# A change to a kernel

A Trainium2 kernel in raw Bass. Each change is traced through the code before it is run; then its result is given, and at the end why.

## The inputs

From the reference program:

~~~python
D_MODEL = 1024
BATCH = 1
SEQ = 1024
DEPTH = 1
DEC_BATCH = 1
DEC_SEQ = 32
PAST_LEN = 128
CHUNK = 64
D_MIX = D_MODEL
W_A = D_MIX // 2
W_B = D_MIX - W_A
LRU_BLOCKS = 8
LRU_BW = W_A // LRU_BLOCKS
CONV_W = 4
LRU_C = 8.0
H_B = 4
DK = W_B // H_B
DV = W_B // H_B
N_ADA = 6
PEER_HEADS = 8
N_KEYS = 128
N_EXPERTS = N_KEYS * N_KEYS
D_QUERY = 256
PEER_TOPK = 16
PEER_BLOCK = 128
EPS = 1e-6
OFF_XA = 0
OFF_GA = OFF_XA + W_A
OFF_Q = OFF_GA + W_A
OFF_K = OFF_Q + W_B
OFF_V = OFF_K + W_B
OFF_O = OFF_V + W_B
OFF_I = OFF_O + W_B
OFF_F = OFF_I + H_B
N_IN = OFF_F + H_B
kernel_name = 'hybrid_rglru_mlstm_peer_stream'
~~~

The reference program's inputs, by name, type and shape:

~~~text
x_prompt: float32 [1, 1024, 1024]
x_sample: float32 [1, 32, 1024]
c_prompt: float32 [1, 1024]
c_sample: float32 [1, 1024]
state_lru_h: float32 [1, 1, 512]
state_lru_conv: float32 [1, 1, 3, 512]
state_mlstm_C: float32 [1, 1, 4, 128, 128]
state_mlstm_n: float32 [1, 1, 4, 128]
state_mlstm_m: float32 [1, 1, 4]
norm1_w: float32 [1, 1024]
ada_w: float32 [1, 1024, 6144]
ada_b: float32 [1, 6144]
w_in: float32 [1, 1024, 3080]
b_in: float32 [1, 3080]
conv_w: float32 [1, 4, 512]
conv_b: float32 [1, 512]
lru_wr: float32 [1, 8, 64, 64]
lru_br: float32 [1, 512]
lru_wi: float32 [1, 8, 64, 64]
lru_bi: float32 [1, 512]
lru_lambda: float32 [1, 512]
mlstm_norm_w: float32 [1, 512]
w_out: float32 [1, 1024, 1024]
norm2_w: float32 [1, 1024]
peer_wq: float32 [1, 1024, 2048]
peer_k1: float32 [1, 128, 128]
peer_k2: float32 [1, 128, 128]
peer_u: float32 [1, 16384, 1024]
peer_v: float32 [1, 16384, 1024]
final_norm_w: float32 [1024]
~~~

## The kernel

This version passes the check below. Parts that the changes do not touch are left out, as marked.

~~~python
from contextlib import ExitStack
import concourse.bass as bass
from concourse import mybir
F32 = mybir.dt.float32
BF16 = mybir.dt.bfloat16
I32 = mybir.dt.int32
U32 = mybir.dt.uint32
ALU = mybir.AluOpType
ACT = mybir.ActivationFunctionType
AXX = mybir.AxisListType.X
P = 128
D = 1024
KD = D // P
SEQ, DEC = 1024, 32
T = SEQ + DEC
NT = SEQ // P + 1
W_A = W_B = 512
FT = W_A // P
CONV_W = 4
PAD = CONV_W - 1
LRU_C = 8.0
H_B = 4
DK = P
N_IN = 2 * W_A + 4 * W_B + 2 * H_B
HEADS, TOPK = 8, 16
GROUPS = P // DEC
TOPK_S = TOPK // GROUPS
TILE_SLOTS = HEADS * TOPK
RING = 8
# ... lines 30 to 35 stand in the diff
LG = UL // 3
NEG = -1.0e30
NEG_MAX = -3.0e38
# ... lines 39 to 44 left out
OUTS = [(1, SEQ, D), (1, DEC, D), (1, 1, W_A), (1, 1, PAD, W_A), (1, 1, H_B, DK, DK), (1, 1, H_B, DK),
        (1, 1, H_B), (1, 1, W_A), (1, 1, PAD, W_A), (1, 1, H_B, DK, DK), (1, 1, H_B, DK), (1, 1, H_B)]
# ... lines 47 to 50 left out
def build(nc, A, outs):
    with ExitStack() as ctx:
        def sb(name, shape, dt=F32):
            return ctx.enter_context(nc.sbuf_tensor(name, shape, dt))
        def sem(name):
            return ctx.enter_context(nc.semaphore(name))
        mod_dram = nc.dram_tensor("mod_dram", (2, 6 * D), F32, kind="Internal").ap()
        x1_dram = nc.dram_tensor("x1_dram", (T, D), F32, kind="Internal").ap()
        r_hT = sb("r_hT", [P, KD * T])
        r_qk = sb("r_qk", [P, NT * D])
        r_vo = sb("r_vo", [P, NT * (4 * 129 + 512)])
        r_yT = sb("r_yT", [P, KD * T])
        r_w = sb("r_w", [P, 12288])
        r_wq = sb("r_wq", [P, 4 * 516])
        ident = sb("ident", [P, P])
        ones = sb("ones", [P, P])
        mask = sb("mask", [P, P])
        seleye = sb("seleye", [H_B, H_B, P])
        r_wr = sb("r_wr", [P, 2 * FT * P])
        wrd, wid = (r_wr[:, i * FT * P:(i + 1) * FT * P].rearrange("p (f n) -> p f n", f=FT) for i in range(2))
        kTt = sb("kTt", [P, 2, P])
        pos16 = sb("pos16", [P, TOPK])
        prm = sb("prm", [P, 552])
        gidx = sb("gidx", [P, HEADS * TOPK], I32)
        gate = sb("gate", [P, HEADS * TOPK])
        mixc = sb("mixc", [P, 32])
# ... lines 77 to 84 stand in the diff
        kT = r_qk[:, 4 * T:8 * T].rearrange("p (h t) -> p h t", h=H_B)
        yT = r_yT[:, :].rearrange("p (k t) -> p k t", k=KD)
        lru = [r_vo[:, i * XL:(i + 1) * XL] for i in range(8)] + [r_yT[:, 4 * T + i * XL:4 * T + (i + 1) * XL] for i in range(3)]
        xpad, ga, uu = lru[0:2], lru[2:4], lru[4:6]
        rr, ii, aa, dd, pp = lru[6], lru[7], lru[8], lru[9], lru[10]
        wv = r_w[:, 4096:8192].rearrange("p (k n) -> p k n", k=KD)
        wo = r_w[:, 8192:12288].rearrange("p (k n) -> p k n", k=KD)
        vext = r_vo[:, 0:NT * 516].rearrange("p (t h e) -> p t h e", t=NT, h=H_B)
        og = r_vo[:, NT * 516:NT * 1028].rearrange("p (t n) -> p t n", t=NT)
        ra = [r_yT[0:8, (4 + i) * T:(5 + i) * T] for i in range(4)]
# ... lines 95 to 104 left out
        wout = r_w[:, 4096:12288].rearrange("p (k n) -> p k n", k=KD)
# ... lines 106 to 110 left out
        wqs = [wq_half[h // 4][:, h % 4] for h in range(HEADS)]
# ... lines 112 to 129 left out
        qrt, qrs, nsv0, psm, prs, fss, frs = (work(1) for _ in range(7))
        dots = mixc[:, 0:RING]
        sq, kd, gd, th, wc = (mixc[:, RING + 2 * i:RING + 2 * i + 2] for i in range(5))
        gidx_t = gidx[:, :].rearrange("p (h j) -> p h j", h=HEADS)
        gate_t = gate[:, :].rearrange("p (h j) -> p h j", h=HEADS)
        g2b, fwb = r_wr[:, :], r_vo[:, 8192:8192 + D]
        g2s = h2[0:DEC, 0, :]
        fdump = udump[0]
        at = [0]
        def col(n):
# ... lines 140 to 165 stand in the diff
        wcd = col(36).rearrange("p (c h) -> p c h", c=NT)
        wcb = col(36).rearrange("p (c h) -> p c h", c=NT)
        den = col(4)
        rden = col(4)
        epsc = col(1)
        sel32 = col(DEC)
        ssq2 = col(NT)
        rstd2 = col(NT)
        assert at[0] <= 552, at[0]
        ra2 = sb("colsx", [P, NT * 12])
# ... lines 176 to 189 stand in the diff
        w_ld = [sem(f"w_ld{i}") for i in range(12)]
        vo_ld, wout_ld = [sem("v_ld"), sem("o_ld")], sem("wout_ld")
        z_mm, z_ev, lg_mm, lg_ev = (sem(n) for n in ("z_mm", "z_ev", "lg_mm", "lg_ev"))
        conv_done, rg_ready, lru_ac, lru_d3, lru_d4a, lru_bx, lru_scan, lru_y = (sem(n) for n in (
            "conv_done", "rg_ready", "lru_ac", "lru_d3", "lru_d4a", "lru_bx", "lru_scan", "lru_y"))
        lam_abs, lam_exp, c8_ready = sem("lam_abs"), sem("lam_exp"), sem("c8_ready")
        f_ld, f_abs, f_exp, row_ready, row_exp, row_tr, col_ready = (sem(n) for n in (
            "f_ld", "f_abs", "f_exp", "row_ready", "row_exp", "row_tr", "col_ready"))
        v_ones, og_ready = sem("v_ones"), sem("og_ready")
        st_ld = sem("st_ld")
        negm_ready, k_tr, kw_ready, s_mm, d_mm, d_exp, p_ready, c_mm, c_upd, n_mm, i_mm, n_ev, nd_done, h_ready, h_sq = (
            sem(n) for n in ("negm_ready", "k_tr", "kw_ready", "s_mm", "d_mm", "d_exp", "p_ready", "c_mm", "c_upd",
                             "n_mm", "i_mm", "n_ev", "nd_done", "h_ready", "h_sq"))
        h_rt, y_ready, y_tr, y_ev = sem("h_rt"), sem("y_ready"), sem("y_tr"), sem("y_ev")
        bc_ld, a2_ready = sem("bc_ld"), sem("a2_ready")
        xr_ld = [sem(f"xr_ld{i}") for i in range(4)]
        x1_st = [sem(f"x1_st{i}") for i in range(4)]
# ... lines 207 to 213 stand in the diff
            "q_mm", "q_sb", "q_rt", "r_mm", "r_cp", "p_in", "p_exp", "idx_ready"))
        wq_ld = [sem(f"wq_ld{h}") for h in range(HEADS)]
        e_ld = [sem(f"e_ld{j}") for j in range(RING)]
        dot_done, dg_ready, v_free, acc_free = (sem(n) for n in ("dot_done", "dg_ready", "v_free", "acc_free"))
        route_step, gate_step, w_step, fin_step = sem("route_step"), sem("gate_step"), sem("w_step"), sem("fin_step")
        g2_ld, x1_ld, f_var, f_rt, y_out, y_st = (sem(n) for n in (
# ... lines 220 to 226 stand in the diff
            def mark(self, ins):
                self.n += 1
                ins.then_inc(self.s, 1)
            def need(self):
                self.eng.wait_ge(self.s, self.base + self.n)
            def link(self, ins):
                self.mark(ins)
                self.need()
        def number(t, h):
            return t * HEADS + h
# ... lines 237 to 255 left out
        def ahead(t, h, r, rn):
            if h < HEADS - 2:
                return t, h + 2, r
            return (t + 1, h + 2 - HEADS, rn) if rn else (None, None, None)
# ... lines 260 to 264 left out
        def blk(b):
            return b[:-1], int(b[-1]), (zcol[b[:-1]] + int(b[-1]))
        def col_view(a, n):
# ... lines 268 to 305 stand in the diff
                    sp.wait_ge(h2_ready, t - 3)
                sp.dma_start(xr[0:rows(t), t % 4, :], xs[t]).then_inc(xr_ld[t % 4], 16)
# ... lines 308 to 314 stand in the diff
                sp.wait_ge(x1_st[s], 16 * (3 if s == 0 else 2))
            x1_t = x1_dram[0:SEQ].rearrange("(t p) d -> t p d", p=P)
            y_t = outs[0][0].rearrange("(t p) d -> t p d", p=P)
            def finish(t, r, src, dst):
                sp.dma_start(x1s[0:r], src).then_inc(x1_ld, 16)
                sp.wait_ge(y_out, t + 1)
                sp.dma_start(dst, h2[0:r, t, :]).then_inc(y_st, 16)
            finish(0, P, x1_t[0], y_t[0])
            sp.wait_ge(y_st, 16)
            with sp.Fori(1, NT - 2) as t:
                finish(t, P, x1_t[t], y_t[t])
            sp.dma_start(g2s, mod_dram[1, 5 * D:6 * D].partition_broadcast(DEC)).then_inc(g2_ld, 16)
            finish(NT - 2, P, x1_t[NT - 2], y_t[NT - 2])
            finish(NT - 1, DEC, x1_dram[SEQ:T], outs[1][0])
            sp.wait_ge(y_st, 16 * NT)
# ... lines 330 to 337 stand in the diff
            ch.link(nc.gpsimd.affine_select(out=mask[:, :], in_=mask[:, :], compare_op=ALU.is_ge, fill=NEG, base=0,
                                            pattern=[[1, P]], channel_multiplier=-1))
            ch.link(nc.gpsimd.affine_select(out=seleye[:, :, :], in_=seleye[:, :, :], compare_op=ALU.not_equal, fill=1.0,
# ... lines 341 to 377 stand in the diff
            for n in range(2):
                pool.dma_start(bvo[n], A["b_in"][:, 2048 + n * W_B:2048 + (n + 1) * W_B]).then_inc(bvo_ld, 16)
            pool.dma_start(cst[:, 2, :, 0:DK], A["state_mlstm_C"][0, 0].rearrange("h k v -> k h v")).then_inc(st_ld, 16)
            pool.dma_start(cst[:, 2, :, DK:DK + 1], A["state_mlstm_n"][0, 0].rearrange("h (k j) -> k h j", j=1),
                           allow_slow_non_contiguous=True).then_inc(st_ld, 16)
            def store(dst, src):
                n_out[0] += 16
                pool.dma_start(dst, src, allow_slow_non_contiguous=True).then_inc(out_st, 16)
            pool.wait_ge(lru_y, 2 * FT)
            for s in range(2):
                store(outs[2 + 5 * s][0, 0].rearrange("(f p) -> p f", p=P), hl[:, s, :])
                for f in range(FT):
# ... lines 390 to 398 left out
            for dst, c in ((g1b, 2), (sh2b, 3), (a2b, 4)):
                for s in range(2):
                    n = P if s == 0 else DEC
                    pool.dma_start(dst[0:n, s, :], mod_dram[s, c * D:(c + 1) * D].partition_broadcast(n)).then_inc(bc_ld, 16)
            pool.dma_start(n2b, A["norm2_w"][0].partition_broadcast(P)).then_inc(bc_ld, 16)
# ... lines 404 to 407 left out
            table = A["peer_uv"]
            def tile(t, p, r, rn):
                for h in range(HEADS):
# ... lines 411 to 416 left out
                            .then_inc(e_ld[place(t, h, j)], 16)
            each_tile(pool, tile)
            pool.wait_ge(out_st, n_out[0])
# ... lines 420 to 442 stand in the diff
                for j in range(2):
                    if t >= 2:
                        pe.wait_ge((x_evd, x_eva)[j], t - 1)
                    for k in range(4):
                        m = nc.tensor.transpose(ps[:, 2 + 2 * (t % 2) + j, k * P:k * P + r],
                                                xin[0:r, t, (4 * j + k) * P:(4 * j + k + 1) * P], ident[0:r, 0:r])
                    m.then_inc(x_tr, 1)
            for b in range(6, 12):
                ada_block(b)
            pe.wait_ge(mod_ev, 12)
# ... lines 453 to 455 left out
            def z_bank():
                u = unit[0]
                unit[0] += 1
                if u >= 4:
# ... lines 460 to 473 stand in the diff
                                pe.wait_ge(lg_ev, gunit[0] - 3)
                            nc.tensor.matmul(ps[:, 4 + gunit[0] % 4, 0:LG], w[:, f, :], uu[f % 2][:, g * LG:(g + 1) * LG],
# ... lines 476 to 478 left out
                pe.wait_ge(w_ld[nblk % 12], 16 * (nblk // 12 + 1))
                for g in range(3):
                    bank = z_bank()
                    for k in range(KD):
                        m = nc.tensor.matmul(ps[:, bank, 0:ZG], wblk[:, nblk % 12, k, :], hT[:, k, g * ZG:(g + 1) * ZG],
# ... lines 484 to 489 stand in the diff
                    m = nc.tensor.matmul(ps[0:8, bank, 0:ZG], wif[:, k, :], hT[:, k, g * ZG:(g + 1) * ZG],
                                         start=k == 0, stop=k == KD - 1)
                m.then_inc(z_mm, 1)
            pe.wait_ge(bvo_ld, 32)
            for t in range(NT):
                r = rows(t)
                for n, w in enumerate((wv, wo)):
                    bank = z_bank()
                    if t == 0:
                        pe.wait_ge(vo_ld[n], 16)
                    for k in range(KD):
# ... lines 501 to 510 left out
            nc.tensor.matmul(ps[:, 4, 128:164], ones[0:H_B, :], wcd[0:H_B], start=True, stop=True).then_inc(row_tr, 1)
            pe.wait_ge(z_ev, 51 + 2 * NT)
            pe.wait_ge(col_ready, 2)
            def front(t):
# ... lines 515 to 523 left out
                dst = ps[0:r, 1, :].rearrange("p (h t) -> p h t", h=H_B)[:, :, 0:r]
# ... lines 525 to 527 left out
                nc.tensor.matmul(dst, ones[0:H_B, 0:r], negm[:, t % 2, :, 0:r], start=False, stop=True).then_inc(d_mm, 1)
# ... lines 529 to 538 left out
            def back(t):
# ... lines 540 to 551 left out
                src = t % 2 if t < NT - 1 else 2
# ... lines 553 to 572 left out
            pe.wait_ge(wout_ld, 16)
# ... lines 574 to 595 left out
            def query(t, h, p, r):
# ... lines 597 to 599 left out
                if isinstance(t, int) and t == 0:
                    pe.wait_ge(wq_ld[h], 16)
# ... lines 602 to 606 left out
            def scores(m, r):
# ... lines 608 to 610 left out
                for c in range(2):
                    nc.tensor.matmul(ps[0:r, 5, c * P:(c + 1) * P], qts[:, c, 0:r], kTt[:, c, :], start=True, stop=True)
                for c in range(2):
                    mm = nc.tensor.matmul(ps[0:r, 6, 0:1], qsq[:, c, 0:r], ones[:, 0:1], start=c == 0, stop=c == 1)
                mm.then_inc(r_mm, 1)
            def mix(t, h, p, r, j):
# ... lines 617 to 619 left out
                row = ring[place(t, h, j)]
                for c in range(2):
# ... lines 622 to 627 stand in the diff
            for h in range(2):
                query(0, h, 0, P)
                scores(h, P)
            def tile(t, p, r, rn):
                k = slots(r)
                for h in range(HEADS):
# ... lines 634 to 647 left out
        def _(act):
            ch = Chain(act, act_step)
# ... lines 650 to 658 stand in the diff
            for t in range(NT):
                r = rows(t)
                if t:
                    act.wait_ge(x_sq, t)
# ... lines 663 to 670 stand in the diff
                act.wait_ge(x_tr, 2 * t + 2)
# ... lines 672 to 678 stand in the diff
            act.wait_ge(c8_ready, 1)
            unit = 0
            def evac_z(b):
                nonlocal unit
                kind, j, cb = blk(b)
                if kind == "xa":
                    dst, off = xpad[j % 2], PAD
                    if j >= 2:
                        act.wait_ge(conv_done, j - 1)
                elif kind == "ga":
                    dst, off = ga[j % 2], 0
                    if j >= 2:
                        act.wait_ge(lru_y, 2 * (j - 1))
                else:
                    dst, off = (qT if kind == "q" else kT)[:, j, :], 0
                gap = PAD if kind in ("xa", "ga") else 0
                scale, bias = (DK ** -0.5, binq[:, j:j + 1]) if kind == "q" else (1.0, binT[:, cb:cb + 1])
                for g in range(3):
# ... lines 697 to 700 left out
                    if n < ZG:
                        m = nc.scalar.activation(dst[:, off + SEQ + gap:off + gap + T], ps[:, unit % 4, n:ZG], ACT.Identity,
                                                 scale=scale, bias=bias)
                    m.then_inc(z_ev, 1)
                    unit += 1
            def gates(f):
                if f:
                    act.wait_ge(lru_scan, f)
                for w, (dst, bias) in enumerate(((rr, nbr), (ii, nbi))):
                    for g in range(3):
                        v = f * 6 + w * 3 + g
                        act.wait_ge(lg_mm, v + 1)
                        nc.scalar.activation(dst[:, g * LG:(g + 1) * LG], ps[:, 4 + v % 4, 0:LG], ACT.Exp, scale=-1.0,
                                             bias=bias[:, f:f + 1]).then_inc(lg_ev, 1)
            def decays(f):
# ... lines 716 to 719 left out
                nc.scalar.activation(rr[:, 0:UL], rr[:, 0:UL], ACT.Tanh, scale=c8[:, f:f + 1]).then_inc(lru_ac, 1)
            def roots(f):
                act.wait_ge(lru_d3, f + 1)
                nc.scalar.activation(pp[:, 0:UL], pp[:, 0:UL], ACT.Exp, scale=-GELU_S).then_inc(lru_d4a, 1)
# ... lines 724 to 732 left out
            act.wait_ge(lru_y, 2 * FT)
            for g in range(3):
                act.wait_ge(z_mm, unit + 1)
                nc.scalar.activation(zif[:, g * ZG:(g + 1) * ZG], ps[0:8, unit % 4, 0:ZG], ACT.Identity,
                                     bias=bif[0:8]).then_inc(z_ev, 1)
                unit += 1
            def evac_vo(t):
# ... lines 740 to 742 left out
                nc.scalar.activation(vext[0:r, t, :, 0:DK], ps[0:r, unit % 4, :].rearrange("p (h e) -> p h e", h=H_B),
                                     ACT.Copy).then_inc(z_ev, 1)
                act.wait_ge(z_mm, unit + 2)
                nc.scalar.activation(og[0:r, t, :], ps[0:r, (unit + 1) % 4, :], ACT.Exp, scale=-1.0).then_inc(z_ev, 1)
                unit += 2
            for t in range(NT):
                evac_vo(t)
                if t == 2:
                    act.wait_ge(f_abs, 1)
                    nc.scalar.activation(nmr, wst, ACT.Exp, scale=-1.0).then_inc(f_exp, 1)
# ... lines 753 to 757 left out
            for t in range(NT):
# ... lines 759 to 778 left out
                for h in range(H_B):
                    if t or h:
                        act.wait_ge(h_sq, 4 * t + h)
                    m = nc.scalar.activation(kwj[0:r], hh[0:r, t, h * P:(h + 1) * P], ACT.Square,
                                             accum_out=ssqh[0:r, 4 * t + h:4 * t + h + 1]).then_inc(h_sq, 1)
            act.wait_ge(h_rt, 1)
            nc.scalar.activation(ssqh, ssqh, ACT.Sqrt).then_inc(h_rt, 1)
            for t in range(NT):
                r = rows(t)
                act.wait_ge(y_tr, t + 1)
                nc.scalar.activation(yT[:, 4:8, t * P:t * P + r],
                                     ps[:, t % 2, :].rearrange("p (j t) -> p j t", j=4)[:, :, 0:r], ACT.Copy).then_inc(y_ev, 1)
            for t in range(NT):
# ... lines 792 to 795 left out
                nc.scalar.activation(sq2[0:r], xr[0:r, t % 4, :], ACT.Square, accum_out=ssq2[0:r, t:t + 1]).then_inc(x1_sq, 1)
# ... lines 797 to 802 left out
            def turned(t, j, p, r):
                act.wait_ge(h2_tr, t * 2 + (j + 1))
                nc.scalar.activation(h2T[:, p, 4 * j:4 * j + 4, 0:r],
                                     ps[:, 7, :].rearrange("p (k t) -> p k t", k=4)[:, :, 0:r],
                                     ACT.Copy).then_inc(h2_ev, 1)
# ... lines 808 to 813 left out
            def norm(m, r):
                act.wait_ge(r_mm, m + 2)
                act.wait_ge(r_cp, m + 1)
                nc.scalar.activation(qrt[0:r], ps[0:r, 6, 0:1], ACT.Sqrt, scale=1.0 / DQ, bias=epsc[0:r]).then_inc(q_rt, 1)
# ... lines 818 to 822 left out
            def weight(t, h, r, j):
# ... lines 824 to 831 left out
                wch.link(nc.scalar.activation(wc[:, i:i + 1], th[:, i:i + 1], ACT.Identity, scale=gd[:, i:i + 1],
                                              bias=gd[:, i:i + 1]))
                assert wch.n == K_W
                act.wait_ge(v_free, s + 5)
                nc.scalar.activation(diag[:, j % 4, 0:r], (ident if r == P else sel32)[:, 0:r], ACT.Copy,
                                     scale=wc[:, i:i + 1]).then_inc(dg_ready, 1)
# ... lines 838 to 848 left out
            def tile(t, p, r, rn):
                k = slots(r)
                for h in range(HEADS):
                    ta, ha, ra = ahead(t, h, r, rn)
                    for j in range(k):
# ... lines 854 to 856 left out
                        if j == 1 and (h < HEADS - 1 or rn):
                            softmax(number(t, h) + 1, r if h < HEADS - 1 else rn)
# ... lines 859 to 867 left out
        def _(dve):
            V = nc.vector
# ... lines 870 to 883 stand in the diff
            link(V.reciprocal(rstd1, ssq))
# ... lines 885 to 894 stand in the diff
                    link(m)
            dve.wait_ge(mul1_ready, 1)
            for t in range(NT):
                r, s = rows(t), stream(t)
# ... lines 899 to 905 stand in the diff
                link(V.tensor_scalar(w, y, 2.0, None, ALU.add))
                link(V.reciprocal(w, w))
# ... lines 908 to 910 left out
                for c in reversed(LOG1P[:-1]):
                    link(V.scalar_tensor_tensor(p, p, c, w, ALU.add, ALU.mult))
                link(V.scalar_tensor_tensor(p, p, 1.0, y, ALU.add, ALU.mult))
                link(V.tensor_scalar(p, p, 2.0, None, ALU.mult))
            dve.wait_ge(lam_exp, 1)
            log1p(lt1, lt2, c8)
            link(V.tensor_scalar(lt1, lam, -1.0, 0.0, ALU.mult, ALU.max))
            link(V.tensor_tensor(c8, c8, lt1, ALU.add))
            link(V.tensor_scalar(c8, c8, LRU_C, None, ALU.mult))
            link(V.tensor_scalar(nc8, c8, -1.0, None, ALU.mult))
# ... lines 921 to 929 stand in the diff
                link(V.memset(ga[i][:, SEQ:SEQ + PAD], 0.0))
            V.tensor_scalar(binq, binT[:, 8:12], DK ** -0.5, None, ALU.mult).then_inc(c8_ready, 1)
            def conv(f):
                x, u = xpad[f % 2], uu[f % 2][:, 0:UL]
                link(V.tensor_copy(x[:, PAD + SEQ:2 * PAD + SEQ], cv0[:, f, :]))
                dve.wait_ge(z_ev, 3 * (zblocks.index(f"xa{f}") + 1))
                link(V.tensor_scalar(u, x[:, 0:UL], convw[:, 0, f:f + 1], convb[:, f:f + 1], ALU.mult, ALU.add))
                for k in range(1, CONV_W):
                    link(V.scalar_tensor_tensor(u, x[:, k:k + UL], convw[:, k, f:f + 1], u, ALU.mult, ALU.add))
                link(V.tensor_copy(cvn[:, 0, f, :], x[:, SEQ:SEQ + PAD]))
# ... lines 940 to 960 left out
            def outer(f):
# ... lines 962 to 970 left out
                link(V.tensor_tensor_scan(u[:, 0:SEQ], a[:, 0:SEQ], i[:, 0:SEQ], 0.0, ALU.mult, ALU.add))
                V.tensor_tensor_scan(u[:, s0:UL], a[:, s0:UL], i[:, s0:UL], h0T[:, f:f + 1], ALU.mult, ALU.add).then_inc(lru_scan, 1)
                dve.wait_ge(lru_scan, f + 1)
                link(V.tensor_copy(hl[:, 0, f:f + 1], u[:, SEQ - 1:SEQ]))
                link(V.tensor_copy(hl[:, 1, f:f + 1], u[:, UL - 1:UL]))
                V.tensor_tensor(yT[:, f, 0:SEQ], u[:, 0:SEQ], p[:, 0:SEQ], ALU.mult).then_inc(lru_y, 1)
# ... lines 977 to 984 stand in the diff
                if f + 1 < FT:
                    conv(f + 1)
# ... lines 987 to 1010 left out
            V.tensor_tensor(wcr[0:H_B], mprev[0:H_B], mlast[0:H_B], ALU.subtract).then_inc(row_ready, 1)
# ... lines 1012 to 1028 left out
            def front(t):
# ... lines 1030 to 1032 left out
                V.scalar_tensor_tensor(negm[:, t % 2, :, 0:r], mro[:, c].unsqueeze(1).broadcast_to([H_B, H_B, r]), -1.0,
                                       seleye[:, :, 0:r], ALU.mult, ALU.mult).then_inc(negm_ready, 1)
# ... lines 1035 to 1045 left out
            def carry(t):
                src, dst = (t % 2, (t + 1) % 2) if t < NT - 1 else (2, 3)
# ... lines 1048 to 1086 left out
            V.tensor_scalar(ssqh, ssqh, 1.0 / DK, EPS, ALU.mult, ALU.add).then_inc(h_rt, 1)
# ... lines 1088 to 1102 left out
            for t in range(NT):
# ... lines 1104 to 1109 left out
                V.tensor_tensor(x, x, h2[0:r, t, :], ALU.add).then_inc(x1_ready, 1)
                dve.wait_ge(x1_sq, t + 1)
                V.tensor_scalar(rstd2[0:r, t:t + 1], ssq2[0:r, t:t + 1], 1.0 / D, EPS, ALU.mult, ALU.add).then_inc(x1_rt, 1)
# ... lines 1113 to 1115 left out
                V.tensor_tensor(h2[0:r, t, :], h2[0:r, t, :], sh2b[0:r, s, :], ALU.add).then_inc(h2_ready, 1)
# ... lines 1117 to 1127 left out
            half = [slice(c * TOPK, (c + 1) * TOPK) for c in range(2)]
            lo = [slice(c * TOPK, c * TOPK + 8) for c in range(2)]
            hi = [slice(c * TOPK + 8, c * TOPK + 16) for c in range(2)]
            def parts(r):
# ... lines 1132 to 1239 left out
            def final_square(t, r):
# ... lines 1241 to 1243 left out
                V.tensor_scalar(frs[0:r], fss[0:r], 1.0 / D, EPS, ALU.mult, ALU.add).then_inc(f_var, 1)
# ... lines 1245 to 1328 left out
def kernel(**inputs):
    import numpy as _np
    import concourse.bacc as _bacc
    from concourse.bass_utils import run_bass_kernel_spmd as _run
    nc = _bacc.Bacc("TRN2", target_bir_lowering=False, num_devices=1)
    arrays, A = {}, {}
# ... lines 1335 to 1340 stand in the diff
        A[name] = nc.dram_tensor(f"in_{name}", a.shape, mybir.dt.from_np(a.dtype), kind="ExternalInput").ap()
    outs = [nc.dram_tensor(f"out_{i}", s, F32, kind="ExternalOutput").ap() for i, s in enumerate(OUTS)]
    build(nc, A, outs)
    r = _run(nc, [arrays], core_ids=[0])
    return tuple(r.results[0][f"out_{i}"] for i in range(len(OUTS)))
~~~

## The check

Each version is built for the chip and then run in the instruction-level simulator with its race detector on. The run must end, and the outputs must be finite and agree with the reference within bounds. A version can fail by a data race, a semaphore race, a deadlock, NaN or inf, wrong values, a read of memory that it has not written, or a refusal by the build. The simulator fills memory that was never written with NaN and refuses most reads of bytes that still belong to an earlier tile.

## Change 1, to the kernel above

~~~diff
--- before.py
+++ after.py
@@ -30,6 +30,7 @@
 N_SLOTS = (NT - 1) * TILE_SLOTS + HEADS * TOPK_S
 DQ = 256
 EPS = 1e-6
+N_PRM = 162
 ZG = T // 3
 XL = PAD + SEQ + PAD + DEC
 UL = XL - PAD
@@ -77,8 +78,8 @@
         hT = r_hT[:, :].rearrange("p (k t) -> p k t", k=KD)
         xin = r_vo[:, 0:NT * D].rearrange("p (t d) -> p t d", t=NT)
         ada = r_w[:, :].rearrange("p (s k n) -> p s k n", s=3, k=KD)
-        abias = r_yT[0:1, 0:1536].rearrange("p (s n) -> p s n", s=3)
-        modrow = r_yT[0:2, 1536:2560].rearrange("p (s n) -> p s n", s=2)
+        abias = r_qk[0:2, 0:6 * D].rearrange("p (b n) -> p b n", b=12)
+        modrow = r_yT[0:2, 0:2048].rearrange("p (s n) -> p s n", s=4)
         sq_junk = r_yT[:, 2560:3584]
         wblk = r_w[:, :].rearrange("p (s k n) -> p s k n", s=12, k=KD)
         qT = r_qk[:, 0:4 * T].rearrange("p (h t) -> p h t", h=H_B)
@@ -140,26 +141,28 @@
             at[0] += n
             return prm[:, at[0] - n:at[0]]
         cT = col(16).rearrange("p (s k) -> p s k", s=2)
+        n1T = col(8)
+        binT = col(16)
+        bif = col(1)
+        convw = col(16).rearrange("p (k f) -> p k f", k=CONV_W)
+        convb, nbr, nbi, lam = (col(4) for _ in range(4))
+        h0T = col(4)
+        cv0 = col(12).rearrange("p (f r) -> p f r", f=FT)
+        mprev = col(NT)
+        wif = col(64).rearrange("p (k n) -> p k n", k=KD)
+        assert at[0] == N_PRM
         ce = col(16).rearrange("p (s k) -> p s k", s=2)
         csil = col(16).rearrange("p (s k) -> p s k", s=2)
-        n1T = col(8)
-        modT = col(32).rearrange("p (a s k) -> p a s k", a=2, s=2)
+        modT = col(32).rearrange("p (a k s) -> p a k s", a=2, s=2)
         mul1 = col(16).rearrange("p (s k) -> p s k", s=2)
-        binT = col(16)
         binq = col(4)
-        bif = col(1)
-        convw = col(16).rearrange("p (k f) -> p k f", k=CONV_W)
-        convb, nbr, nbi, lam, lt1, lt2, c8, nc8 = (col(4) for _ in range(8))
-        h0T = col(4)
-        cv0 = col(12).rearrange("p (f r) -> p f r", f=FT)
+        lt1, lt2, c8, nc8 = (col(4) for _ in range(4))
         hl = col(8).rearrange("p (s f) -> p s f", s=2)
         cvn = col(24).rearrange("p (s f r) -> p s f r", s=2, f=FT)
-        wif = col(64).rearrange("p (k n) -> p k n", k=KD)
         ssq = col(NT)
         rstd1 = col(NT)
         ssqh = col(36)
         rsth = col(36)
-        mprev = col(NT)
         mend = col(2)
         mlast = col(NT)
         wcr = col(NT)
@@ -176,14 +179,14 @@
         colT = ra2[:, :].rearrange("p (t a h) -> p t a h", t=NT, a=3)
         nwb = r_qk[:, 8 * T:8 * T + W_B]
         bvo = [r_wr[0:1, i * W_B:(i + 1) * W_B] for i in range(2)]
-        kts = r_yT[:, 3584:3840]
         kwj = r_hT[:, 8200:8328]
         sq2 = r_vo[:, 7168:8192]
         ps = ctx.enter_context(nc.psum_tensor("ps", [P, 8, 512], F32))
-        ld_c, ld_prm, ld_x, ld_modT = sem("ld_c"), sem("ld_prm"), sem("ld_x"), sem("ld_modT")
+        ld_prm, ld_ab, ld_wri, ld_nw, ld_x, mod_tr = (sem(n) for n in (
+            "ld_prm", "ld_ab", "ld_wri", "ld_nw", "ld_x", "mod_tr"))
         ada_ld = [sem(f"ada_ld{i}") for i in range(3)]
         ada_mm, mod_ev = sem("ada_mm"), sem("mod_ev")
-        mod_st = [sem(f"mod_st{i}") for i in range(2)]
+        mod_st = [sem(f"mod_st{i}") for i in range(4)]
         c_exp, c_silu = sem("c_exp"), sem("c_silu")
         consts, x_sq, x_rt, x_sc, x_tr, x_evd, x_eva, mul1_ready = (sem(n) for n in (
             "consts", "x_sq", "x_rt", "x_sc", "x_tr", "x_evd", "x_eva", "mul1_ready"))
@@ -207,7 +210,7 @@
         o_mm, x1_ready, x1_sq, x1_rt, h2_ready, h2_tr, h2_ev = (sem(n) for n in (
             "o_mm", "x1_ready", "x1_sq", "x1_rt", "h2_ready", "h2_tr", "h2_ev"))
         rep_done = sem("rep_done")
-        kt_ld, kt_tr, kt_ready = sem("kt_ld"), sem("kt_tr"), sem("kt_ready")
+        kt_ld = sem("kt_ld")
         dve_step, act_step, pool_step = sem("dve_step"), sem("act_step"), sem("pool_step")
         out_st, bvo_ld = sem("out_st"), sem("bvo_ld")
         q_mm, q_sb, q_rt, r_mm, r_cp, p_in, p_exp, idx_ready = (sem(n) for n in (
@@ -220,7 +223,7 @@
             "g2_ld", "x1_ld", "f_var", "f_rt", "y_out", "y_st"))
         pool_turn, pe_turn, dve_turn = sem("pool_turn"), sem("pe_turn"), sem("dve_turn")
         N_STATE_STORES = 2 * (1 + FT + 1 + 2)
-        n_out, n_prm = [0], [0]
+        n_out = [0]
         class Chain:
             def __init__(self, eng, s):
                 self.eng, self.s, self.n, self.base = eng, s, 0, 0
@@ -268,38 +271,31 @@
             return a.rearrange("(j p) -> p j", p=P)
         @block.sync
         def _(sp):
-            sp.dma_start(cT[:, 0, :], A["c_prompt"].rearrange("a (k p) -> p (a k)", p=P),
-                         allow_slow_non_contiguous=True).then_inc(ld_c, 16)
-            sp.dma_start(cT[:, 1, :], A["c_sample"].rearrange("a (k p) -> p (a k)", p=P),
-                         allow_slow_non_contiguous=True).then_inc(ld_c, 16)
-            ada_v = A["ada_w"][0].rearrange("(k p) n -> p k n", p=P)
+            sp.dma_start(prm[:, 0:N_PRM], A["params"]).then_inc(ld_prm, 16)
             for b in range(12):
                 if b >= 3:
                     sp.wait_ge(ada_mm, b - 2)
-                sp.dma_start(ada[:, b % 3], ada_v[:, :, b * 512:(b + 1) * 512]).then_inc(ada_ld[b % 3], 16)
-                sp.dma_start(abias[:, b % 3, :], A["ada_b"][:, b * 512:(b + 1) * 512]).then_inc(ada_ld[b % 3], 16)
-            win_v = A["w_in"][0].rearrange("(k p) n -> p k n", p=P)
+                sp.dma_start(ada[:, b % 3], A["ada_w"][b].rearrange("p (k n) -> p k n", k=KD)).then_inc(ada_ld[b % 3], 16)
+                if b == 0:
+                    sp.dma_start(abias, A["ada_b"][0].rearrange("(b n) -> b n", b=12).partition_broadcast(2)).then_inc(ld_ab, 16)
             for i, b in enumerate(zblocks):
                 if i < 12:
                     sp.wait_ge(ada_mm, 10 + i // 4)
                 else:
                     sp.wait_ge(z_mm, 3 * (i - 11))
-                c = blk(b)[2] * P
-                sp.dma_start(wblk[:, i % 12], win_v[:, :, c:c + P]).then_inc(w_ld[i % 12], 16)
+                sp.dma_start(wblk[:, i % 12], A["w_lin"][blk(b)[2]].rearrange("p (k n) -> p k n", k=KD)).then_inc(w_ld[i % 12], 16)
             for n, dst in enumerate((wv, wo)):
                 sp.wait_ge(z_mm, 3 * (8 + 4 * n))
-                c = 2 * W_A + (2 + n) * W_B
-                sp.dma_start(dst, win_v[:, :, c:c + W_B]).then_inc(vo_ld[n], 16)
+                sp.dma_start(dst, A["w_vo"][n].rearrange("p (k n) -> p k n", k=KD)).then_inc(vo_ld[n], 16)
             sp.wait_ge(z_mm, 51 + 2 * NT)
-            sp.dma_start(wout, A["w_out"][0].rearrange("(k p) n -> p k n", p=P)).then_inc(wout_ld, 16)
+            sp.dma_start(wout, A["w_out"].rearrange("p (k n) -> p k n", k=KD)).then_inc(wout_ld, 16)
             sp.wait_ge(col_ready, 2)
-            wq_v = A["peer_wq"][0].rearrange("(k p) (h n) -> p k h n", p=P, h=HEADS)
             xs = [A["x_prompt"][0, t * P:(t + 1) * P, :] for t in range(NT - 1)] + [A["x_sample"][0]]
             for t in range(NT):
                 if t == 4:
                     sp.wait_ge(y_ev, NT)
                     for h in range(4):
-                        sp.dma_start(wqs[h], wq_v[:, :, h, :]).then_inc(wq_ld[h], 16)
+                        sp.dma_start(wqs[h], A["peer_wq"][h].rearrange("p (k n) -> p k n", k=KD)).then_inc(wq_ld[h], 16)
                 if t >= 4:
                     sp.wait_ge(x1_st[t % 4], 16 * (t // 4))
                     sp.wait_ge(x1_sq, t - 3)
@@ -308,7 +304,7 @@
             sp.wait_ge(h2_ready, NT)
             sp.wait_ge(x1_sq, NT)
             for h in range(4, HEADS):
-                sp.dma_start(wqs[h], wq_v[:, :, h, :]).then_inc(wq_ld[h], 16)
+                sp.dma_start(wqs[h], A["peer_wq"][h].rearrange("p (k n) -> p k n", k=KD)).then_inc(wq_ld[h], 16)
             sp.dma_start(g2b, mod_dram[0, 5 * D:6 * D].partition_broadcast(P)).then_inc(g2_ld, 16)
             sp.dma_start(fwb, A["final_norm_w"].partition_broadcast(P)).then_inc(g2_ld, 16)
             for s in range(4):
@@ -330,8 +326,7 @@
         @block.gpsimd
         def _(pool):
             ch = Chain(pool, pool_step)
-            for m, v in ((ident[:, :], 0.0), (mask[:, :], 0.0), (seleye[:, :, :], 0.0), (wrd[:, :, :], 0.0),
-                         (wid[:, :, :], 0.0), (ones[:, :], 1.0), (ssq, 1.0), (ssqh, 1.0), (ssq2, 1.0)):
+            for m, v in ((ident[:, :], 0.0), (mask[:, :], 0.0), (seleye[:, :, :], 0.0), (ones[:, :], 1.0), (ssq, 1.0), (ssqh, 1.0), (ssq2, 1.0)):
                 ch.link(nc.gpsimd.memset(m, v))
             ch.link(nc.gpsimd.affine_select(out=ident[:, :], in_=ident[:, :], compare_op=ALU.not_equal, fill=1.0, base=0,
                                             pattern=[[-1, P]], channel_multiplier=1))
@@ -341,37 +336,14 @@
                                             base=0, pattern=[[-1, H_B], [0, P]], channel_multiplier=1))
             nc.gpsimd.iota(pos16[:, :], pattern=[[1, TOPK]], base=0, channel_multiplier=0,
                            allow_small_or_imprecise_dtypes=True).then_inc(consts, 1)
-            def load(dst, src):
-                n_prm[0] += 16
-                pool.dma_start(dst, src, allow_slow_non_contiguous=True).then_inc(ld_prm, 16)
-            load(n1T, col_view(A["norm1_w"][0], 8))
-            load(binT, col_view(A["b_in"][0, 0:2048], 16))
-            load(bif[0:8], A["b_in"][0, 3072:3080].rearrange("(p j) -> p j", j=1))
-            load(convw, A["conv_w"][0].rearrange("k (f p) -> p k f", p=P))
-            for dst, nm in ((convb, "conv_b"), (nbr, "lru_br"), (nbi, "lru_bi"), (lam, "lru_lambda")):
-                load(dst, col_view(A[nm][0], 4))
-            load(h0T, col_view(A["state_lru_h"][0, 0], 4))
-            for f in range(FT):
-                load(cv0[:, f, :], A["state_lru_conv"][0, 0, :, f * P:(f + 1) * P].rearrange("r p -> p r"))
-            for half in range(2):
-                hs = slice(64 * half, 64 * half + 64)
-                load(wrd[hs, :, hs], A["lru_wr"][0, half::2].rearrange("n c d -> c n d"))
-                load(wid[hs, :, hs], A["lru_wi"][0, half::2].rearrange("n c d -> c n d"))
-            load(wif, A["w_in"][0, :, 3072:3080].rearrange("(k p) n -> p k n", p=P))
-            load(nwb[:, :], A["mlstm_norm_w"][0].partition_broadcast(P))
-            load(mprev[0:H_B, NT - 1:NT], A["state_mlstm_m"][0, 0].rearrange("(p j) -> p j", j=1))
-            for b in range(12):
+            pool.dma_start(kTt[:, :, :], A["peer_kT"]).then_inc(kt_ld, 16)
+            pool.dma_start(r_wr[:, :], A["lru_wri"]).then_inc(ld_wri, 16)
+            pool.dma_start(nwb[:, :], A["mlstm_norm_w"][0].partition_broadcast(P)).then_inc(ld_nw, 16)
+            for b in range(4, 12):
                 pool.wait_ge(mod_ev, b + 1)
-                pool.dma_start(mod_dram[:, b * 512:(b + 1) * 512], modrow[:, b % 2, :]).then_inc(mod_st[b % 2], 16)
-                if b == 3:
-                    for s in range(2):
-                        pool.wait_ge(mod_st[s], 32)
-                    for a in range(2):
-                        for s in range(2):
-                            pool.dma_start(modT[:, a, s, :], col_view(mod_dram[s, a * D:(a + 1) * D], 8),
-                                           allow_slow_non_contiguous=True).then_inc(ld_modT, 16)
-            for s in range(2):
-                pool.wait_ge(mod_st[s], 96)
+                pool.dma_start(mod_dram[:, b * 512:(b + 1) * 512], modrow[:, b % 4, :]).then_inc(mod_st[b % 4], 16)
+            for s in range(4):
+                pool.wait_ge(mod_st[s], 32)
             pool.wait_ge(z_ev, 51)
             pool.dma_start(fro, zif[H_B:2 * H_B, :]).then_inc(f_ld, 16)
             pool.wait_ge(lg_mm, 24)
@@ -420,23 +392,22 @@
         @block.tensor
         def _(pe):
             def ada_block(b):
-                pe.wait_ge(ada_ld[b % 3], 32 * (b // 3 + 1))
+                pe.wait_ge(ada_ld[b % 3], 16 * (b // 3 + 1))
                 if b >= 2:
                     pe.wait_ge(mod_ev, b - 1)
                 out = ps[0:2, b % 2, :]
                 for k in range(KD):
-                    nc.tensor.matmul(out, csil[:, :, k], ada[:, b % 3, k, :], start=k == 0, stop=False)
-                nc.tensor.matmul(out, ones[0:1, 0:2], abias[:, b % 3, :], start=False, stop=True).then_inc(ada_mm, 1)
+                    m = nc.tensor.matmul(out, csil[:, :, k], ada[:, b % 3, k, :], start=k == 0, stop=k == KD - 1)
+                m.then_inc(ada_mm, 1)
             pe.wait_ge(consts, 1)
             pe.wait_ge(c_silu, 1)
-            for b in range(4):
+            for b in range(5):
                 ada_block(b)
-            pe.wait_ge(kt_ld, 32)
-            for i in range(2):
-                m = nc.tensor.transpose(ps[:, 6, i * P:(i + 1) * P], kts[:, i * P:(i + 1) * P], ident[:, :])
-            m.then_inc(kt_tr, 1)
-            for b in range(4, 6):
-                ada_block(b)
+            for i in range(16):
+                m = nc.tensor.transpose(ps[:, 6, 2 * i:2 * i + 2], modrow[:, i // 4, (i % 4) * P:(i % 4 + 1) * P],
+                                        ident[0:2, 0:2])
+            m.then_inc(mod_tr, 1)
+            ada_block(5)
             for t in range(NT):
                 r = rows(t)
                 pe.wait_ge(x_sc, t + 1)
@@ -460,14 +431,13 @@
                     pe.wait_ge(z_ev, u - 3)
                 return u % 4
             gunit = [0]
-            pe.wait_ge(kt_ready, 1)
             nblk = 0
             for b in lb:
                 if b[0] == "G":
                     f = int(b[1])
                     pe.wait_ge(conv_done, f + 1)
                     if f == 0:
-                        pe.wait_ge(ld_prm, n_prm[0])
+                        pe.wait_ge(ld_wri, 16)
                     for w in (wrd, wid):
                         for g in range(3):
                             if gunit[0] >= 4:
@@ -484,6 +454,7 @@
                                              start=k == 0, stop=k == KD - 1)
                     m.then_inc(z_mm, 1)
                 nblk += 1
+            pe.wait_ge(ld_prm, 16)
             for g in range(3):
                 bank = z_bank()
                 for k in range(KD):
@@ -622,6 +593,7 @@
                     mm = nc.tensor.matmul(ps[0:r, 2 * p + c, :], diag[:, j % 4, 0:r], row[:, D + c * 512:D + (c + 1) * 512],
                                           start=h == 0 and j == 0, stop=h == HEADS - 1 and j == k - 1)
                 mm.then_inc(v_free, 1)
+            pe.wait_ge(kt_ld, 16)
             pe.sem_inc(v_free, RING)
             for j in range(2):
                 turn(0, j, P)
@@ -650,9 +622,7 @@
             for t in range(NT - 1):
                 act.dma_start(xin[:, t, :], A["x_prompt"][0, t * P:(t + 1) * P, :]).then_inc(ld_x, 16)
             act.dma_start(xin[0:DEC, NT - 1, :], A["x_sample"][0]).then_inc(ld_x, 16)
-            for i, nm in enumerate(("peer_k1", "peer_k2")):
-                act.dma_start(kts[:, i * P:(i + 1) * P], A[nm][0]).then_inc(kt_ld, 16)
-            act.wait_ge(ld_c, 32)
+            act.wait_ge(ld_prm, 16)
             nc.scalar.activation(ce, cT, ACT.Exp, scale=-1.0).then_inc(c_exp, 1)
             act.wait_ge(ld_x, 16 * NT)
             act.wait_ge(consts, 1)
@@ -663,8 +633,6 @@
                 nc.scalar.activation(sq_junk[0:r], xin[0:r, t, :], ACT.Square, accum_out=ssq[0:r, t:t + 1]).then_inc(x_sq, 1)
             act.wait_ge(x_sq, NT + 1)
             nc.scalar.activation(ssq, ssq, ACT.Sqrt).then_inc(x_rt, 1)
-            act.wait_ge(kt_tr, 1)
-            nc.scalar.activation(kTt[:, :, :], ps[:, 6, 0:256].rearrange("p (c k) -> p c k", c=2), ACT.Copy).then_inc(kt_ready, 1)
             act.wait_ge(mul1_ready, 1)
             for t in range(NT):
                 r = rows(t)
@@ -672,7 +640,7 @@
                 s = stream(t)
                 for k in range(4):
                     m = nc.scalar.activation(hT[:, 4 + k, t * P:t * P + r], ps[:, 3 + 2 * (t % 2), k * P:k * P + r], ACT.Identity,
-                                             scale=mul1[:, s, 4 + k:5 + k], bias=modT[:, 0, s, 4 + k:5 + k])
+                                             scale=mul1[:, s, 4 + k:5 + k], bias=modT[:, 0, 4 + k, s:s + 1])
                 m.then_inc(x_eva, 1)
             act.wait_ge(lam_abs, 1)
             nc.scalar.activation(lt1, lt1, ACT.Exp, scale=-1.0).then_inc(lam_exp, 1)
@@ -870,14 +838,16 @@
             ch = Chain(dve, dve_step)
             link = ch.link
             dve.wait_ge(c_exp, 1)
+            dve.wait_ge(ld_prm, 16)
             link(V.tensor_scalar(ce, ce, 1.0, None, ALU.add))
             link(V.reciprocal(ce, ce))
             V.tensor_tensor(csil, cT, ce, ALU.mult).then_inc(c_silu, 1)
+            def mod_row(b):
+                dve.wait_ge(ada_mm, b + 1)
+                V.tensor_tensor(modrow[:, b % 4, :], ps[0:2, b % 2, :], abias[:, b, :], ALU.add).then_inc(mod_ev, 1)
+            dve.wait_ge(ld_ab, 16)
             for b in range(4):
-                dve.wait_ge(ada_mm, b + 1)
-                if b >= 2:
-                    dve.wait_ge(mod_st[b % 2], 16 * (b // 2))
-                V.tensor_copy(modrow[:, b % 2, :], ps[0:2, b % 2, :]).then_inc(mod_ev, 1)
+                mod_row(b)
             dve.wait_ge(x_sq, NT)
             V.tensor_scalar(ssq, ssq, 1.0 / D, EPS, ALU.mult, ALU.add).then_inc(x_sq, 1)
             dve.wait_ge(x_rt, 1)
@@ -885,10 +855,10 @@
             for t in range(NT):
                 r = rows(t)
                 V.tensor_scalar(xin[0:r, t, :], xin[0:r, t, :], rstd1[0:r, t:t + 1], None, ALU.mult).then_inc(x_sc, 1)
-            dve.wait_ge(ld_prm, n_prm[0])
-            dve.wait_ge(ld_modT, 64)
+            dve.wait_ge(mod_tr, 1)
+            link(V.tensor_copy(modT, ps[:, 6, 0:32].rearrange("p (a k s) -> p a k s", a=2, s=2)))
             for s in range(2):
-                m = V.scalar_tensor_tensor(mul1[:, s, :], modT[:, 1, s, :], 1.0, n1T, ALU.add, ALU.mult)
+                m = V.scalar_tensor_tensor(mul1[:, s, :], modT[:, 1, :, s], 1.0, n1T, ALU.add, ALU.mult)
                 if s:
                     m.then_inc(mul1_ready, 1)
                 else:
@@ -899,7 +869,7 @@
                 dve.wait_ge(x_tr, 2 * t + 1)
                 for k in range(4):
                     m = V.tensor_scalar(hT[:, k, t * P:t * P + r], ps[:, 2 + 2 * (t % 2), k * P:k * P + r], mul1[:, s, k:k + 1],
-                                        modT[:, 0, s, k:k + 1], ALU.mult, ALU.add)
+                                        modT[:, 0, k, s:s + 1], ALU.mult, ALU.add)
                 m.then_inc(x_evd, 1)
             V.scalar_tensor_tensor(lt1, lam, -1.0, lam, ALU.mult, ALU.max).then_inc(lam_abs, 1)
             def log1p(y, w, p):
@@ -921,9 +891,9 @@
             link(V.tensor_scalar(nbr, nbr, -1.0, None, ALU.mult))
             link(V.tensor_scalar(nbi, nbi, -1.0, None, ALU.mult))
             for b in range(4, 12):
-                dve.wait_ge(ada_mm, b + 1)
-                dve.wait_ge(mod_st[b % 2], 16 * (b // 2))
-                V.tensor_copy(modrow[:, b % 2, :], ps[0:2, b % 2, :]).then_inc(mod_ev, 1)
+                if b >= 8:
+                    dve.wait_ge(mod_st[b % 4], 16)
+                mod_row(b)
             dve.wait_ge(x_tr, 2 * NT)
             for i in range(2):
                 link(V.memset(xpad[i][:, 0:PAD], 0.0))
@@ -977,8 +947,9 @@
                 V.tensor_tensor(yT[:, f, SEQ:T], u[:, s0:UL], p[:, s0:UL], ALU.mult).then_inc(lru_y, 1)
                 dve.wait_ge(lru_y, 2 * f + 2)
             dve.wait_ge(c8_ready, 1)
-            for i in range(2):
-                dve.wait_ge(mod_st[i], 96)
+            for i in range(4):
+                dve.wait_ge(mod_st[i], 32)
+            dve.wait_ge(ld_nw, 16)
             conv(0)
             for f in range(FT):
                 gate_values(f)
@@ -1335,6 +1306,32 @@
     laid = dict(inputs)
     u, v = laid.pop("peer_u"), laid.pop("peer_v")
     laid["peer_uv"] = _np.concatenate([_np.asarray(u)[0], _np.asarray(v)[0]], axis=1)
+    col = lambda a, n: _np.asarray(a).reshape(n, P).T
+    win = _np.asarray(laid.pop("w_in"))[0].reshape(KD, P, N_IN)
+    params = _np.zeros((P, N_PRM), _np.float32)
+    parts = [col(laid.pop("c_prompt")[0], KD), col(laid.pop("c_sample")[0], KD), col(laid.pop("norm1_w")[0], KD),
+             col(laid["b_in"][0, 0:2048], 16), _np.zeros((P, 1), _np.float32),
+             _np.concatenate([col(w, FT) for w in _np.asarray(laid.pop("conv_w"))[0]], axis=1)]
+    parts += [col(laid.pop(nm)[0], FT) for nm in ("conv_b", "lru_br", "lru_bi", "lru_lambda")]
+    parts += [col(laid.pop("state_lru_h")[0, 0], FT),
+              _np.asarray(laid.pop("state_lru_conv"))[0, 0].reshape(PAD, FT, P).transpose(2, 1, 0).reshape(P, FT * PAD),
+              _np.zeros((P, NT), _np.float32), win[:, :, 3072:3080].transpose(1, 0, 2).reshape(P, 64)]
+    params[:, :] = _np.concatenate(parts, axis=1)
+    params[0:8, 56] = _np.asarray(laid["b_in"])[0, 3072:3080]
+    params[0:H_B, 97] = _np.asarray(laid.pop("state_mlstm_m"))[0, 0]
+    laid["params"] = params
+    wri = _np.zeros((2, 2, 64, FT, 2, 64), _np.float32)
+    for i, nm in enumerate(("lru_wr", "lru_wi")):
+        w = _np.asarray(laid.pop(nm))[0].reshape(FT, 2, 64, 64)
+        for half in range(2):
+            wri[i, half, :, :, half, :] = w[:, half].transpose(1, 0, 2)
+    laid["lru_wri"] = wri.transpose(1, 2, 0, 3, 4, 5).reshape(P, 2 * FT * P)
+    laid["ada_w"] = _np.asarray(laid["ada_w"])[0].reshape(KD, P, 12, 512).transpose(2, 1, 0, 3).reshape(12, P, KD * 512)
+    laid["w_lin"] = win[:, :, 0:2048].reshape(KD, P, 16, P).transpose(2, 1, 0, 3).reshape(16, P, D)
+    laid["w_vo"] = win[:, :, 2048:3072].reshape(KD, P, 2, 512).transpose(2, 1, 0, 3).reshape(2, P, KD * 512)
+    laid["w_out"] = _np.asarray(laid["w_out"])[0].reshape(KD, P, D).transpose(1, 0, 2).reshape(P, KD * D)
+    laid["peer_wq"] = _np.asarray(laid["peer_wq"])[0].reshape(KD, P, HEADS, DQ).transpose(2, 1, 0, 3).reshape(HEADS, P, KD * DQ)
+    laid["peer_kT"] = _np.stack([_np.asarray(laid.pop(nm))[0].T for nm in ("peer_k1", "peer_k2")], axis=1)
     for name, a in laid.items():
         a = _np.ascontiguousarray(a)
         arrays[f"in_{name}"] = a
~~~

### Trace

1. The diff in order.
 - N_PRM = 162.
 - `abias` moves to r_qk[0:2, 0:6144]. `modrow` becomes four 512-wide slots in r_yT[0:2, 0:2048].
 - The prm columns are reordered, and modT becomes (a k s).
 - `kts` goes. Semaphores ld_ab, ld_wri, ld_nw and mod_tr come; mod_st grows to 4.
 - SP loads the packed params and pre-tiled weights.
 - Pool drops the small loads and the wrd/wid memsets, loads kTt, r_wr and nwb, and stores only rows 4..11.
 - PE drops the bias matmul, runs five ada blocks, then 16 transposes of modrow into bank 6, then block 5.
 - ACT drops the key copy and waits on ld_prm.
 - DVE adds the bias in `mod_row`, copies modT out of PSUM, and has new mod_st and ld_nw waits.
 - The host packs params, lru_wri, weights and keys.

2. Ada loads. For b=4, SP waits `ada_mm >= 2`, then loads slot 1. PE waits `ada_ld[1] >= 16*(4//3+1)` = 32. One DMA per block now increments by 16, and b=1 and b=4 give 32. For b=11, slot 2 needs 16*4 = 64, from b=2, 5, 8, 11. The ada_mm count stays one per block, with `stop=k == KD - 1` closing each group. These counts agree.

3. abias. It is read by DVE after `dve.wait_ge(ld_ab, 16)`. The view [2,12,512] matches the broadcast [2,12,512]. qT and kT later overwrite r_qk. ACT's first evacuation waits on z_mm, whose PE matmuls follow `pe.wait_ge(mod_ev, 12)`, and mod_ev 12 is the last abias read. nwb starts at column 8*1056 = 8448, beyond 6144, so it is disjoint.

4. mod_row as an operand pattern: one PSUM input and one SBUF input, fp32, both on partitions 0 and 1. It has a single PSUM tensor input, so it is legal for VectorE. The transposes take [2,128] with ident[0:2,0:2] into ps[:,6,2i:2i+2], 2 fp32 columns each, 32 in all. i = 4b+kk gives a = i//8 and k = i%8, with the stream last. This matches the (a k s) view used by `modT[:, 0, 4 + k, s:s + 1]`.

5. Are the four modrow slots complete before PE reads them? PE's waits come only from `if b >= 2: pe.wait_ge(mod_ev, b - 1)`.
 - b=2 waits for 1, b=3 for 2, b=4 for 3.
 - DVE raises mod_ev to 1 with row 0, 2 with row 1, 3 with row 2, 4 with row 3.
 - After `for b in range(5)`, PE has therefore seen 3.
 - The next instructions are the transposes over `modrow[:, i // 4, ...]`. For i = 12..15 that is slot 3, written by mod_row(3), whose signal is mod_ev = 4.
 - The wait for 4 belongs to `ada_block(5)`, after the transposes.

6. Could another chain order mod_row(3) ahead of transpose 12? mod_row(3) starts at ada_mm >= 4, which block 3 raises. Block 4 waits on ada_ld[1] >= 32; that load waits on ada_mm 2, which says nothing of row 3. consts and c_silu are earlier. No store or other PE wait stands between. Block 4's eight matmuls probably give DVE time, but that is duration and not order. The Trainium skill's big-picture page says engines are independent and synchronize only through semaphores, so DVE's write of r_yT[0:2, 1536:2048] and PE's read of it are unordered. This is a data race.

7. Slot reuse. mod_row(4) overwrites slot 0, but DVE passed `dve.wait_ge(mod_tr, 1)` before it, so the transposes are finished. mod_row(8) waits mod_st[0] >= 16, the store of row 4. The final waits at 32 count two stores per slot: b=4..7 and b=8..11. Rows 0..3 are no longer stored, but they hold columns 0..2047 (a = 0, 1), and the printed mod_dram reads use chunks 2, 3, 4 and 5. yT writes over slots 0..3 follow DVE's four mod_st waits at 32.

8. Deadlock? PE transposes x after block 5, DVE scales x before the mod_tr wait, and block 6 waits mod_ev 5. Row 4 comes after DVE's evacuation of x, which needs only x_tr and mul1. PE issues all x_tr before block 6, and its reuse waits x_evd/x_eva come from DVE and ACT after mul1. There is no cycle.

9. Bank 6. The DVE copy of modT precedes mul1 and therefore conv_done. The lg matmuls using banks 4 + gunit%4 wait conv_done. They are ordered.

10. The params layout. Device offsets:
 - cT 0..15, n1T 16..23, binT 24..39, bif 40.
 - convw 41..56, four 4-column vectors 57..72, h0T 73..76, cv0 77..88.
 - mprev 89..97, wif 98..161. The total is 162.
 Host parts have widths 8+8+8+16+1+16+16+4+12+9+64 = 162. `params[0:H_B, 97]` hits mprev[NT-1]. But `params[0:8, 56]` is the last convw column, tap 3 of f=3, and bif at column 40 stays zero.

11. Effect of step 10. Partitions 0..7 of that conv tap carry gate biases in place of weights, and zif gets no i/f bias. The conv output of eight channels of the RG-LRU then goes wrong, and so does their state. The values are finite and wrong, on every schedule, but they are seen only when outputs are compared.

12. Other loads. r_wr is fully written by lru_wri (1024 columns), and PE waits ld_wri before wrd. kTt is waited by `pe.wait_ge(kt_ld, 16)` before scores. nwb is waited by DVE through ld_nw. wif is waited by PE's ld_prm. ACT reads nbr, binT and bif behind c8_ready or ld_prm. cT's DVE readers wait ld_prm. The pre-tiled w_lin, w_vo, w_out and peer_wq transposes put p first and k next, as the views expect. Pool's memset of ssq lies beyond column 162, apart from the params DMA.

13. Two faults stand. The missing order on modrow slot 3 is met early in the run, and a detector that judges by semaphores reports it on any schedule. The misplaced column 56 is certain but shows only at the final comparison. The forecast is a data race first, with wrong values next if the detector lets the slot 3 read through.

Verdict before the run: it fails with a data race (chance of passing: 3 in 100).

### Result

The version failed with a data race.

~~~text
RaceCondition: Single-core race (core 0)
READ(r_yT) without proper synchronization with prior op WRITE(r_yT) which is DVE instruction #7, but this READ is only synchronized with DVE instructions through #6.
Prior Instruction I-20823 : DVE TensorTensor wait:S[ada_mm]>=4 out=[dt.float32@r_yT_set+1536:[[8448, 2], [1, 512]]] in=[dt.float32@ps_set+512:[[4096, 2], [1, 512]], dt.float32@r_qk_set+1536:[[9216, 2], [1, 512]]] op=AluOpType.add  update:S[mod_ev]++1
Current Instruction I-3685 :  PE Matmult out=[dt.float32@ps_set+3096:[[4096, 128], [1, 2]]] in=[dt.float32@ident_set:[[128, 2], [1, 2]], dt.float32@r_yT_set+1536:[[8448, 2], [1, 128]]] start_tensor_calc=True stop_tensor_calc=True is_transpose=True tile_size=(32, 128) tile_position=(0, 0) 
~~~

## Trying a fix

Step 5 found this race: the message's DVE instruction #7 is row 3 at column 1536, raising `mod_ev` to 4, while the PE read is ordered only through #6, `mod_ev` 3. Step 10's misplaced bias column, 56 instead of 40, is mended too.

~~~diff
--- before.py
+++ after.py
@@ -404,4 +404,5 @@
             for b in range(5):
                 ada_block(b)
+            pe.wait_ge(mod_ev, 4)
             for i in range(16):
                 m = nc.tensor.transpose(ps[:, 6, 2 * i:2 * i + 2], modrow[:, i // 4, (i % 4) * P:(i % 4 + 1) * P],
@@ -1318,5 +1319,5 @@
               _np.zeros((P, NT), _np.float32), win[:, :, 3072:3080].transpose(1, 0, 2).reshape(P, 64)]
     params[:, :] = _np.concatenate(parts, axis=1)
-    params[0:8, 56] = _np.asarray(laid["b_in"])[0, 3072:3080]
+    params[0:8, 40] = _np.asarray(laid["b_in"])[0, 3072:3080]
     params[0:H_B, 97] = _np.asarray(laid.pop("state_mlstm_m"))[0, 0]
     laid["params"] = params
~~~

The wait for 4 puts all four `modrow` writes before the transposes. It cannot block, because row 3 needs only `ada_mm` 4 from block 3, already issued; row 4 stays behind `mod_tr`. Column 40 is `bif` (16 + 8 + 16), and column 56 keeps its conv tap. No count changes. The remaining risk is another fault behind the race, in left-out readers of the moved data or in the host packing. Chance of passing: 88 in 100.

The patched version passed the check.

The run confirms that the patched version passes in the simulator; it was not run on a chip. The wait cures the race. It gives up overlap of the first transposes with row 3's add. No run tested the column 40 hunk alone, so it is not proven. The forecast's "row 3 needs only `ada_mm` 4" is false: `dve.wait_ge(ld_ab, 16)` also stands before it, and depends on neither the transposes nor `mod_tr`.

## Why change 1 failed

A wait counts only where it stands: the one inside `ada_block(5)` covers the right write but comes after the reads. The rule comes from the Trainium skill's big-picture page: engines run in parallel and are ordered only by semaphores. A chip has the same missing order and could transpose stale bytes into modT; how often is not run.

Before the change PE did not read `modrow`: modT came from `mod_dram` by DMA, behind `mod_st` and `ld_modT`.

The trace in hindsight. The forecast was right. Steps 5 and 6 decided it, and both hold. Steps 10 and 11 found a second fault, the literal index in `params[0:8, 56]`, where bif is column 40: 8+8+8+16 = 40. The patched version changes that index as well; that column 56 alone gives wrong values is not run. The pass in the simulator agrees with step 8's freedom from deadlock and step 7's slot reuse. Steps 3, 9 and 12 lean partly on left-out lines.

To carry over. When a reader on another engine is placed inside a software pipeline whose waits lag behind its blocks, compare the highest semaphore value that engine has waited for with the value the last slot read needs; if it is lower, look for another chain of waits that orders the write before the read. When host-packed columns replace separate loads, add up the widths to check every literal column index.
